# One transformer layer with sparse attention, pooling, gated FFN and embedding gate

A Trainium2 kernel in Tile, and a series of changes to it. Each change is traced through the code, then its result is given.

The kernel runs one layer in three phases: `phase_project` forms q, k, v and a pooling branch, `phase_attention` computes near and strided far attention for eight heads, and `phase_rest` does the output projection, a convolutional gated FFN, a gated embedding and a final norm. Weights and the activations they multiply are split into a `hi` and a `lo` part of type `F32R`, and `mm3` accumulates three of their products in PSUM. Norm statistics go through `rms_scale`, `spread_prep`, which builds two scaled identities (`dg`), and `spread`, which broadcasts them over partitions. Tiles live in ring slots per tag, and results between phases pass through DRAM tiles such as `g.qh`, `g.mh` and `g.wd`. Tile orders the engines by semaphores, TensorE keeps program order under `tc.manual_schedule`, and a `Ticker` places delayed work between matmul groups.

## The inputs

The reference program's inputs, by name, type and shape:

~~~text
x: float32 [1, 2048, 1024]
p: float32 [1, 1, 2048, 256]
ln_mix: float32 [1, 1024]
w_in: float32 [1, 1024, 2048]
pool_w: float32 [1, 4, 128, 128]
pool_scale: float32 [1, 512]
w_out: float32 [1, 1024, 1024]
ln_ffn: float32 [1, 1024]
w_up: float32 [1, 1024, 5632]
conv_w: float32 [1, 3, 5632]
conv_b: float32 [1, 5632]
w_down: float32 [1, 2816, 1024]
ln_ple: float32 [1, 1024]
w_ple_gate: float32 [1, 1024, 1024]
w_ple: float32 [1, 256, 1024]
ln_final: float32 [1024]
~~~

## The kernel

This version passes the check below.

~~~python
import math
from contextlib import ExitStack
import concourse.bass as bass
import concourse.tile as tile
from concourse import mybir
from concourse.masks import make_identity
from concourse._compat import with_exitstack
F32 = mybir.dt.float32
F32R = mybir.dt.float32r
AF = mybir.ActivationFunctionType
ALU = mybir.AluOpType
PSUM = bass.MemoryType.PSUM
DRAM = bass.MemoryType.DRAM
P = 128
D = 1024
KD = D // P
S = 2048
H = 8
DH = 64
NPAIR = H // 2
FF = 2816
NF = FF // P
CH = 512
NCH = S // CH
NQ = S // P
PLE = 256
KP = PLE // P
EPS = 1e-6
BIG = 3.0e38
QSCALE = -(DH ** -0.5)
WINDOWS = (2, 4, 8, 16)
V_MIX, V_FFN, V_PLE, V_FIN = 0, 8, 16, 24
V_PS = 32
V_CW = 36
V_CB = V_CW + 3 * 2 * NF
V_N = V_CB + 2 * NF
class Shared:
    pass
def fp(ap):
    return ap.bitcast(F32)
def rdma(nc, dst, src):
    nc.sync.dma_start(fp(dst) if dst.dtype == F32R else dst, fp(src) if src.dtype == F32R else src)
class Ticker:
    def __init__(self):
        self.todo = []
    def later(self, n, fn):
        self.todo.append([n, fn])
    def tick(self):
        due = []
        for e in self.todo:
            e[0] -= 1
            if e[0] <= 0:
                due.append(e)
        for e in due:
            self.todo.remove(e)
            e[1]()
    def flush(self):
        while self.todo:
            self.tick()
def split(nc, hi, lo, src, low=None):
    nc.scalar.copy(hi, src)
    (low or nc.gpsimd).tensor_tensor(lo, src, fp(hi), op=ALU.subtract)
def mm3(nc, ps, wh, wl, ah, al, first, last):
    nc.tensor.matmul(ps, wh, ah, start=first, stop=False)
    nc.tensor.matmul(ps, wh, al, start=False, stop=False)
    nc.tensor.matmul(ps, wl, ah, start=False, stop=last)
def rms_scale(nc, g, st, acc, n=CH):
    nj = n // P
    for j in range(nj):
        nc.tensor.matmul(st[:, j : j + 1], acc[:, j * P : (j + 1) * P], g.ones, start=True, stop=True)
    ms = g.tiny.tile([P, 4], F32, tag="ms", bufs=2, name="ms")
    nc.scalar.activation(ms[:, :nj], st[:, :nj], AF.Identity, bias=g.eps, scale=1.0 / D)
    pw = g.tiny.tile([P, 4], F32, tag="pw", bufs=8, name="pw")
    nc.gpsimd.tensor_tensor(pw[:, :nj], ms[:, :nj], g.mhalf[:, :nj], op=ALU.pow)
    return pw
def spread_prep(nc, g, pool, pw, n=CH):
    nj = n // P
    ph = g.tiny.tile([P, 4], F32R, tag="ph", bufs=2, name="ph")
    pl = g.tiny.tile([P, 4], F32, tag="pl", bufs=2, name="pl")
    nc.vector.tensor_copy(ph[:, :nj], pw[:, :nj])
    nc.vector.tensor_tensor(pl[:, :nj], pw[:, :nj], fp(ph[:, :nj]), op=ALU.subtract)
    dgs = []
    for part in (fp(ph), pl):
        dg = g.f32r_tile(pool).rearrange("p (a b) -> p a b", a=4)
        nc.vector.tensor_tensor(
            dg[:, :nj],
            g.ident[:, None, :].to_broadcast([P, nj, P]),
            part[:, :nj, None].to_broadcast([P, nj, P]),
            op=ALU.mult,
        )
        dgs.append(dg)
    return dgs
def spread(nc, pool, g, bc, dgs, n=CH):
    nj = n // P
    for i, dg in enumerate(dgs):
        nc.tensor.matmul(bc[:, :n], g.onesr, dg[:, :nj].rearrange("p a b -> p (a b)"), start=i == 0, stop=i == 1)
    if pool is None:
        return bc
    inv = pool.tile([P, CH], F32, tag="inv", bufs=1, name="inv")
    nc.scalar.copy(inv[:, :n], bc[:, :n])
    return inv
def add_square(nc, pool, acc, src, first, nsq=1):
    n = src.shape[-1]
    if first:
        nc.scalar.activation(acc[:, :n], src, AF.Square)
    else:
        sq = pool.tile([P, CH], F32, tag="sq", bufs=nsq, name="sq")
        nc.scalar.activation(sq[:, :n], src, AF.Square)
        nc.vector.tensor_tensor(acc[:, :n], acc[:, :n], sq[:, :n], op=ALU.add)
def normed(nc, g, hi, lo, src, inv, col, eng=None):
    gain = g.vec[:, col : col + 1]
    (eng or nc.vector).tensor_tensor(src, src, inv, op=ALU.mult)
    nc.scalar.activation(hi, src, AF.Copy, scale=gain)
    nc.vector.scalar_tensor_tensor(lo, src, gain, fp(hi), op0=ALU.mult, op1=ALU.subtract)
def phase_project(tc, g, xT, w_in, pool_w, rcnt):
    nc = tc.nc
    tk = g.ticker
    NZ, NV = 6, 3
    chunks = [(0, 256), (256, 256)] + [(t, CH) for t in range(CH, S, CH)]
    with ExitStack() as ctx:
        wres = ctx.enter_context(tc.tile_pool(name="a_w", bufs=1, reuse_waits="tile"))
        sb = ctx.enter_context(tc.tile_pool(name="a_sb", bufs=1, reuse_waits="tile"))
        psum = ctx.enter_context(tc.tile_pool(name="a_ps", bufs=6, space=PSUM, reuse_waits="tile"))
        psum1 = ctx.enter_context(tc.tile_pool(name="a_ps1", bufs=1, space=PSUM, reuse_waits="tile"))
        def small(name):
            return sb.tile([P, CH], F32, tag="raw", bufs=3, name=name)
        def zt(name):
            return sb.tile([P, CH], F32R, tag="z", bufs=NZ, name=name)
        g.f32r_tile = lambda pool: pool.tile([P, CH], F32R, tag="z", bufs=NZ, name="dg")
        def load_w(pool, grp, k, tag, bufs, low=None):
            raw = small(f"wr{grp}_{k}")
            nc.sync.dma_start(raw, w_in[k * P : (k + 1) * P, grp * 512 : (grp + 1) * 512])
            hi = pool.tile([P, 512], F32R, tag=tag + "h", bufs=bufs, name=f"wh{grp}_{k}")
            lo = pool.tile([P, 512], F32R, tag=tag + "l", bufs=bufs, name=f"wl{grp}_{k}")
            split(nc, hi, lo, raw, low)
            return hi, lo
        pw_h = sb.tile([P, 4, P], F32R, tag="pwh", name="pw_h")
        pw_l = sb.tile([P, 4, P], F32R, tag="pwl", name="pw_l")
        rc = sb.tile([P, 4, 16], F32, tag="rc", name="rc")
        tails = [sb.tile([P, 15], F32, tag=f"tail{q}", name=f"tail{q}") for q in range(4)]
        held = {}
        def squares(c):
            t0, n = chunks[c]
            st = Shared()
            st.n, st.xs = n, []
            st.acc = sb.tile([P, CH], F32, tag="acc", name="acc")
            for k in range(KD):
                xk = sb.tile([P, CH], F32, tag="x", bufs=KD, name=f"x{c}_{k}")
                nc.sync.dma_start(xk[:, :n], xT[k, :, t0 : t0 + n])
                st.xs.append(xk)
                add_square(nc, sb, st.acc, xk[:, :n], k == 0, 1)
            return st
        def scale(st):
            pw = rms_scale(nc, g, psum1.tile([P, CH], F32, tag="st", name="st"), st.acc, st.n)
            st.dgs = spread_prep(nc, g, sb, pw, st.n)
        def spread_(st):
            st.inv = spread(nc, None, g, psum1.tile([P, CH], F32, tag="st", name="bc"), st.dgs, st.n)
            st.hn = []
        def norm_k(st, k):
            hi = sb.tile([P, CH], F32R, tag="hnh", bufs=KD, name=f"hnh{k}")
            lo = sb.tile([P, CH], F32R, tag="hnl", bufs=KD, name=f"hnl{k}")
            n = st.n
            normed(nc, g, hi[:, :n], lo[:, :n], st.xs[k][:, :n], st.inv[:, :n], V_MIX + k)
            st.hn.append((hi[:, :n], lo[:, :n]))
        cur = squares(0)
        scale(cur)
        spread_(cur)
        for k in range(KD):
            norm_k(cur, k)
        raw = small("pw_raw")
        nc.gpsimd.dma_start(raw.rearrange("p (a b) -> p a b", a=4), pool_w)
        split(nc, pw_h.rearrange("p a b -> p (a b)"), pw_l.rearrange("p a b -> p (a b)"), raw)
        nc.gpsimd.dma_start(rc, rcnt)
        for c, (t0, n) in enumerate(chunks):
            cs = slice(t0, t0 + n)
            final = c == len(chunks) - 1
            nxt = None
            for gi, grp in enumerate((0, 1, 2, 3) if not final else (0, 1, 3, 2)):
                if gi == 1 and not final:
                    nxt = squares(c + 1)
                if gi == 2 and not final:
                    tk.later(2, lambda st=nxt: scale(st))
                    tk.later(5, lambda st=nxt: spread_(st))
                nt = 4 if grp != 2 else n // P
                ps = [psum.tile([P, CH], F32, tag="b1", name=f"z{c}_{grp}_{j}") for j in range(nt)]
                for k in range(KD):
                    low = nc.vector if n < CH and k % 2 else nc.gpsimd
                    if grp < 3:
                        if c == 0:
                            held[grp, k] = load_w(wres, grp, k, f"w{grp}", KD, low)
                        wh, wl = held[grp, k]
                    else:
                        wh, wl = load_w(sb, grp, k, "wu", 3, low)
                    ah, al = cur.hn[k]
                    for j in range(nt):
                        js = slice(j * P, (j + 1) * P)
                        if grp == 2:
                            mm3(nc, ps[j], ah[:, js], al[:, js], wh, wl, k == 0, k == KD - 1)
                        else:
                            mm3(nc, ps[j][:, :n], wh[:, js], wl[:, js], ah, al, k == 0, k == KD - 1)
                    tk.tick()
                    if gi == 3 and not final:
                        norm_k(nxt, k)
                for j in range(nt):
                    pj = ps[j][:, :n]
                    if grp == 0:
                        hi, lo = zt("qh")[:, :n], zt("ql")[:, :n]
                        nc.scalar.activation(hi, pj, AF.Copy, scale=QSCALE)
                        nc.vector.scalar_tensor_tensor(lo, pj, QSCALE, fp(hi), op0=ALU.mult, op1=ALU.subtract)
                        rdma(nc, g.qh[j][:, cs], hi)
                        rdma(nc, g.ql[j][:, cs], lo)
                    elif grp == 1:
                        hi, lo = zt("kh")[:, :n], zt("kl")[:, :n]
                        nc.scalar.copy(hi, pj)
                        nc.vector.tensor_tensor(lo, pj, fp(hi), op=ALU.subtract)
                        rdma(nc, g.kh[j][:, cs], hi)
                        rdma(nc, g.kl[j][:, cs], lo)
                    elif grp == 2:
                        vt = sb.tile([P, H, 2, DH], F32R, tag="vt", bufs=NV, name="vt")
                        pv = ps[j].rearrange("p (h d) -> p h d", h=H)
                        nc.scalar.copy(vt[:, :, 0, :], pv)
                        nc.vector.tensor_tensor(vt[:, :, 1, :], pv, fp(vt[:, :, 0, :]), op=ALU.subtract)
                        (nc.gpsimd if final else nc.sync).dma_start(fp(g.vs[t0 // P + j]), fp(vt))
                    else:
                        pool_branch(nc, g, sb, psum1, c, j, pj, t0, n, tails[j], rc, pw_h, pw_l, zt, final)
            cur = nxt
        tk.flush()
def pool_branch(nc, g, sb, psum, c, q, ps, t0, n, tail, rc, pw_h, pw_l, zt, final):
    HALO = 15
    w = WINDOWS[q]
    cs = slice(t0, t0 + n)
    u = sb.tile([P, HALO + CH], F32, tag="u", bufs=3, name="u")
    if c == 0:
        nc.gpsimd.memset(u[:, :HALO], 0.0)
    else:
        nc.gpsimd.tensor_copy(u[:, :HALO], tail)
    nc.scalar.copy(u[:, HALO : HALO + n], ps)
    if not final:
        nc.gpsimd.tensor_copy(tail, u[:, n : n + HALO])
    def means():
        cur, first, have, i = u, 0, 1, 0
        while have < w:
            nxt = sb.tile([P, HALO + CH], F32, tag=("sa", "sb")[i % 2], name="ws")
            first += have
            nc.vector.tensor_tensor(
                nxt[:, first : HALO + n], cur[:, first : HALO + n], cur[:, first - have : HALO + n - have], op=ALU.add
            )
            cur, have, i = nxt, have * 2, i + 1
        dl = cur[:, HALO : HALO + n]
        uu = u[:, HALO : HALO + n]
        if c == 0:
            nc.vector.tensor_tensor(dl[:, :16], dl[:, :16], rc[:, q, :], op=ALU.mult)
            nc.vector.tensor_tensor(dl[:, :16], dl[:, :16], uu[:, :16], op=ALU.subtract)
            nc.vector.scalar_tensor_tensor(dl[:, 16:], dl[:, 16:], 1.0 / w, uu[:, 16:], op0=ALU.mult, op1=ALU.subtract)
        else:
            nc.vector.scalar_tensor_tensor(dl, dl, 1.0 / w, uu, op0=ALU.mult, op1=ALU.subtract)
        dh, dlo = zt("dh")[:, :n], zt("dl")[:, :n]
        split(nc, dh, dlo, dl, nc.vector)
        g.ticker.later(2, lambda: finish(dh, dlo))
    def finish(dh, dlo):
        py = psum.tile([P, CH], F32, tag="py", name="py")[:, :n]
        mm3(nc, py, pw_h[:, q, :], pw_l[:, q, :], dh, dlo, True, True)
        sc = g.vec[:, V_PS + q : V_PS + q + 1]
        hi, lo = zt("mh")[:, :n], zt("ml")[:, :n]
        nc.scalar.activation(hi, py, AF.Copy, scale=sc)
        nc.vector.scalar_tensor_tensor(lo, py, sc, fp(hi), op0=ALU.mult, op1=ALU.subtract)
        nc.gpsimd.dma_start(fp(g.mh[4 + q][:, cs]), fp(hi))
        nc.gpsimd.dma_start(fp(g.ml[4 + q][:, cs]), fp(lo))
    if q == 0:
        means()
    else:
        g.ticker.later(2 * q, means)
def phase_attention(tc, g, mx, near_b, far_b):
    nc = tc.nc
    NS = H * NQ
    with ExitStack() as ctx:
        sb = ctx.enter_context(tc.tile_pool(name="b_sb", bufs=1, reuse_waits="tile"))
        ps_s = ctx.enter_context(tc.tile_pool(name="b_s", bufs=1, space=PSUM, reuse_waits="tile"))
        ps_t = ctx.enter_context(tc.tile_pool(name="b_t", bufs=2, space=PSUM, reuse_waits="tile"))
        ps_o = ctx.enter_context(tc.tile_pool(name="b_o", bufs=1, space=PSUM, reuse_waits="tile"))
        heads, steps, groups, pairs = {}, {}, {}, {}
        def load_qk(h):
            t = heads[h] = Shared()
            pr, e = h // 2, h % 2
            rows = slice(DH * e, DH * e + DH)
            t.qhh = sb.tile([P, S], F32R, tag="qhh", bufs=2, name=f"qhh{h}")
            t.qll = sb.tile([P, S], F32R, tag="qll", bufs=2, name=f"qll{h}")
            t.ks = sb.tile([P, S], F32R, tag="ks", bufs=2, name=f"ks{h}")
            t.nb = sb.tile([P, 640], F32, tag="nb", bufs=2, name=f"nb{h}")
            t.fb = sb.tile([P, P], F32, tag="fb", bufs=2, name=f"fb{h}")
            for half in range(2):
                hs = slice(half * DH, half * DH + DH)
                rdma(nc, t.qhh[hs], g.qh[pr][rows, :])
                rdma(nc, t.ks[hs], (g.kh if half == 0 else g.kl)[pr][rows, :])
                rdma(nc, t.qll[hs], g.ql[pr][rows, :])
            nc.sync.dma_start(t.fb, far_b[h])
            nc.sync.dma_start(t.nb, near_b[h])
            t.qr = t.qhh.rearrange("p (i r) -> p r i", r=16)
            t.qlr = t.qll.rearrange("p (i r) -> p r i", r=16)
            t.kr = t.ks.rearrange("p (i r) -> p r i", r=16)
        def load_v(h):
            t = heads[h]
            vflat = g.vs.rearrange("n p h a d -> (n p) h (a d)")
            near_v = vflat.rearrange("(n p) h e -> p n h e", p=P)
            far_v = vflat.rearrange("(j r) h e -> j r h e", r=16)
            t.v1, t.v3 = [], []
            for q in range(4):
                v1 = sb.tile([P, 4, P], F32R, tag="v1", bufs=7, name=f"v1_{h}_{q}")
                v3 = sb.tile([P, 4, P], F32R, tag="v3", bufs=6, name=f"v3_{h}_{q}")
                rdma(nc, v1, near_v[:, 4 * q : 4 * q + 4, h, :])
                rdma(nc, v3, far_v[:, 4 * q : 4 * q + 4, h, :])
                t.v1.append(v1)
                t.v3.append(v3)
        def scores(s):
            h, n = divmod(s, NQ)
            if s % (2 * NQ) == 0:
                pt = pairs[h // 2] = Shared()
                pt.st1 = mx.tile([P, 2, 2, NQ], F32, tag="st1", bufs=2, name="st1")
                pt.st3 = mx.tile([P, 2, 2, 16], F32, tag="st3", bufs=2, name="st3")
                pt.s1 = mx.tile([P, S], F32, tag="s1", bufs=2, name="s1")
                pt.s3 = mx.tile([P, 16, P], F32, tag="s3", bufs=2, name="s3")
            t, pt, e = heads[h], pairs[h // 2], h % 2
            nb = min(n, 4) + 1
            w = nb * P
            k0 = (n + 1 - nb) * P
            ss = ps_s.tile([P, 1024], F32, tag="s", name="ss")
            if nb == 1:
                sv = ss[:, None, 512:640]
                parts = [(ss[:, 512:640], k0, w)]
            else:
                sv = ss.rearrange("p (b x) -> p b x", b=2)[:, :, : w // 2]
                parts = [(sv[:, b, :], k0 + b * (w // 2), w // 2) for b in range(2)]
            qs = slice(n * P, (n + 1) * P)
            for qq, first in ((t.qhh, True), (t.qll, False)):
                for dst, c0, cw in parts:
                    nc.tensor.matmul(dst, qq[:, qs], t.ks[:, c0 : c0 + cw], start=first, stop=not first, skip_group_check=True)
            fv = ss[:, 384:512]
            nc.tensor.matmul(fv, t.qr[:, n, :], t.kr[:, n, :], start=True, stop=False, skip_group_check=True)
            nc.tensor.matmul(fv, t.qlr[:, n, :], t.kr[:, n, :], start=False, stop=True, skip_group_check=True)
            tt = sb.tile([P, 768], F32, tag="tt", bufs=2, name="tt")
            nbp = len(parts)
            bias = t.nb[:, 640 - w :].rearrange("p (b x) -> p b x", b=nbp)
            nm1 = pt.st1[:, 0, e, n : n + 1]
            nm3 = pt.st3[:, 0, e, n : n + 1]
            nc.vector.tensor_tensor_reduce(
                tt[:, 640 - w : 640].rearrange("p (b x) -> p b x", b=nbp), sv, bias, 1.0, BIG, ALU.add, ALU.min, nm1
            )
            nc.vector.tensor_tensor_reduce(tt[:, 640:], fv, t.fb, 1.0, BIG, ALU.add, ALU.min, nm3)
            ee = sb.tile([P, 768], F32, tag="ee", bufs=2, name="ee")
            nc.scalar.activation(
                ee[:, 640 - w : 640], tt[:, 640 - w : 640], AF.Exp, bias=nm1, scale=-1.0, accum_out=pt.st1[:, 1, e, n : n + 1]
            )
            nc.scalar.activation(
                ee[:, 640:], tt[:, 640:], AF.Exp, bias=nm3, scale=-1.0, accum_out=pt.st3[:, 1, e, n : n + 1]
            )
            st = steps[s] = Shared()
            st.ee, st.nb = ee, nb
        def turn(s):
            st = steps[s]
            st.tp = ps_t.tile([P, 1024], F32, tag="t", name="tp")
            for b in range(5 - st.nb, 6):
                bs = slice(b * P, (b + 1) * P)
                nc.tensor.transpose(st.tp[:, bs], st.ee[:, bs], g.ident)
        def high(s):
            if s % 4 == 0:
                gr = groups[s // 4] = Shared()
                gr.h = sb.tile([P, 24, P], F32R, tag="pth", bufs=2, name="pth")
                gr.l = sb.tile([P, 24, P], F32R, tag="ptl", bufs=2, name="ptl")
            gr, st = groups[s // 4], steps[s]
            m = s % 4
            b0, b1 = 6 * m + 5 - st.nb, 6 * m + 6
            st.src = st.tp[:, (5 - st.nb) * P : 6 * P]
            st.dh = gr.h[:, b0:b1, :].rearrange("p a b -> p (a b)")
            st.dl = gr.l[:, b0:b1, :].rearrange("p a b -> p (a b)")
            nc.scalar.copy(st.dh, st.src)
        def low(s):
            st = steps.pop(s)
            nc.vector.tensor_tensor(st.dl, st.src, fp(st.dh), op=ALU.subtract)
        def near_pv(gi, kbs):
            gr, t, q0 = groups[gi], heads[gi // 4], 4 * (gi % 4)
            for kb in kbs:
                if q0 + kb < 0:
                    continue
                lo_m, hi_m = max(0, kb), min(3, kb + 4)
                b0, b1 = 5 * lo_m + kb + 4, 5 * hi_m + kb + 4
                kt = q0 + kb
                last = kb == 3
                for pt in (gr.h, gr.l):
                    nc.tensor.matmul(
                        gr.o1[:, lo_m * P : (hi_m + 1) * P],
                        t.v1[kt // 4][:, kt % 4, :],
                        pt[:, b0 : b1 + 1 : 5, :],
                        start=(kb == 0 and pt is gr.h),
                        stop=(last and pt is gr.l),
                        skip_group_check=True,
                    )
        def far_pv(gi, ms):
            gr, t = groups[gi], heads[gi // 4]
            for m in ms:
                dst = gr.o3[:, m * P : (m + 1) * P]
                vv = t.v3[gi % 4][:, m, :]
                nc.tensor.matmul(dst, vv, gr.h[:, 6 * m + 5, :], start=True, stop=False, skip_group_check=True)
                nc.tensor.matmul(dst, vv, gr.l[:, 6 * m + 5, :], start=False, stop=True, skip_group_check=True)
        def halves_sum(dst, o, e, copy, tail):
            ev = sb.tile([P, CH], F32, tag="ev", bufs=3, name="ev")
            copy(ev, o)
            ot = sb.tile([P, CH], F32, tag="ot", bufs=2, name="ot")
            mine = slice(DH * e, DH * e + DH)
            other = slice(DH * (1 - e), DH * (1 - e) + DH)
            (nc.scalar if tail else nc.sync).dma_start(ot[mine], ev[other])
            nc.gpsimd.tensor_tensor(dst, ev[mine], ot[mine], op=ALU.add)
        def values(gi, part):
            gr = groups[gi]
            h, q = divmod(gi, 4)
            pt, e = pairs[h // 2], h % 2
            mine = slice(DH * e, DH * e + DH)
            if part == 0:
                gr.o1 = ps_o.tile([P, CH], F32, tag="o1", name="o1")
                near_pv(gi, (0, -4))
            elif part == 1:
                gr.o3 = ps_o.tile([P, CH], F32, tag="o3", name="o3")
                near_pv(gi, (-1, -3))
                far_pv(gi, (0,))
            elif part == 2:
                near_pv(gi, (-2, 1))
                far_pv(gi, (1,))
            else:
                near_pv(gi, (2, 3))
                far_pv(gi, (2, 3))
                halves_sum(pt.s1[mine, q * CH : (q + 1) * CH], gr.o1, e, nc.scalar.copy, gi >= 30)
        def values_end(gi):
            gr = groups.pop(gi)
            h, q = divmod(gi, 4)
            pt, e = pairs[h // 2], h % 2
            mine = slice(DH * e, DH * e + DH)
            halves_sum(pt.s3[mine, 4 * q : 4 * q + 4, :].rearrange("p r i -> p (r i)"), gr.o3, e, nc.vector.tensor_copy, gi >= 30)
        with tc.manual_schedule(engines={mybir.EngineType.PE, mybir.EngineType.DVE, mybir.EngineType.Activation}):
            load_qk(0)
            load_v(0)
            for s in range(NS + 10):
                if s < NS:
                    h, n = divmod(s, NQ)
                    if n == 3 and h + 1 < H:
                        load_qk(h + 1)
                    if n == 14 and h + 1 < H:
                        load_v(h + 1)
                    scores(s)
                if 0 <= s - 1 < NS:
                    turn(s - 1)
                v = s - 6
                if 0 <= v < NS:
                    values(v // 4, v % 4)
                if 0 <= s - 1 < NS:
                    high(s - 1)
                if 0 <= s - 2 < NS:
                    low(s - 2)
                v = s - 10
                if 0 <= v < NS and v % 4 == 0:
                    values_end(v // 4)
                for pr in range(NPAIR):
                    base = (pr + 1) * 2 * NQ
                    if s == base + 2:
                        mix_stats(nc, g, mx, ps_o, pr, pairs[pr])
                    if s == base + 8:
                        mix_weights(nc, g, mx, pr, pairs[pr])
                    for c in range(NCH):
                        if s == base + 11 + 5 * c:
                            mix_products(nc, g, mx, pr, pairs[pr], c)
                        if s == base + 15 + 5 * c:
                            mix_store(nc, g, mx, pr, pairs[pr], c)
    return pairs[NPAIR - 1]
def mix_stats(nc, g, sb, psum, pr, pt):
    tp = psum.tile([P, CH], F32, tag="o3", name="tps")
    nc.tensor.transpose(tp[:64, :P], pt.st1.rearrange("p a e n -> p (a e n)"), g.ident)
    sx = sb.tile([64, P], F32, tag="sx", name="sx")
    nc.vector.tensor_copy(sx, tp[:64, :P])
    nc.sync.dma_start(g.std[pr], sx)
    pt.sn = sb.tile([P, 2, 2, 16], F32, tag="sn", name="sn")
    nc.sync.dma_start(
        pt.sn.rearrange("p a e r -> p (a e) r"),
        g.std[pr].rearrange("(ae n) q -> ae (n q)", n=NQ).rearrange("ae (i r) -> i ae r", r=16),
    )
def mix_weights(nc, g, sb, pr, pt):
    sn, st3 = pt.sn, pt.st3
    def sm(name):
        return sb.tile([P, 2, 16], F32, tag=name, name=name)
    lo = sm("lo")
    nc.vector.tensor_tensor(lo, sn[:, 0], st3[:, 0], op=ALU.min)
    wts = sb.tile([P, 2, 2, 16], F32, tag="wts", name="wts")
    ex = sb.tile([P, 2, 2, 16], F32, tag="ex", name="ex")
    nc.gpsimd.tensor_tensor(ex[:, 0], lo, sn[:, 0], op=ALU.subtract)
    nc.gpsimd.tensor_tensor(ex[:, 1], lo, st3[:, 0], op=ALU.subtract)
    nc.scalar.activation(wts, ex, AF.Exp)
    d1, d3 = sm("d1"), sm("d3")
    nc.gpsimd.tensor_tensor(d1, wts[:, 0], sn[:, 1], op=ALU.mult)
    nc.gpsimd.tensor_tensor(d3, wts[:, 1], st3[:, 1], op=ALU.mult)
    nc.gpsimd.tensor_tensor(d1, d1, d3, op=ALU.add)
    rs = sm("rs")
    nc.vector.reciprocal(rs, d1)
    for a in range(2):
        nc.gpsimd.tensor_tensor(wts[:, a], wts[:, a], rs, op=ALU.mult)
    nc.sync.dma_start(
        g.wd[pr].rearrange("ae (i r) -> i ae r", r=16), wts.rearrange("p a e r -> p (a e) r")
    )
def mix_products(nc, g, sb, pr, pt, c):
    cs = slice(c * CH, (c + 1) * CH)
    eng = nc.gpsimd if pr < NPAIR - 1 else nc.vector
    wb = []
    for a in range(2):
        w = sb.tile([P, CH], F32, tag=f"wb{a}", bufs=1, name=f"wb{a}")
        nc.sync.dma_start(
            w, g.wd[pr][2 * a : 2 * a + 2, None, cs].to_broadcast([2, DH, CH])
        )
        wb.append(w)
    m1 = sb.tile([P, CH], F32, tag="m1", bufs=1, name="m1")
    m3 = sb.tile([P, CH], F32, tag="m3", bufs=1, name="m3")
    eng.tensor_tensor(m1, pt.s1[:, cs], wb[0], op=ALU.mult)
    eng.tensor_tensor(
        m3.rearrange("p (i r) -> p i r", r=16),
        pt.s3.rearrange("p r i -> p i r")[:, c * 32 : c * 32 + 32, :],
        wb[1].rearrange("p (i r) -> p i r", r=16),
        op=ALU.mult,
    )
    eng.tensor_tensor(m1, m1, m3, op=ALU.add)
    pt.m1 = m1
def mix_store(nc, g, sb, pr, pt, c):
    cs = slice(c * CH, (c + 1) * CH)
    eng = nc.gpsimd if pr < NPAIR - 1 else nc.vector
    hi = sb.tile([P, CH], F32R, tag="ah", bufs=1, name="ah")
    lo = sb.tile([P, CH], F32R, tag="al", bufs=1, name="al")
    nc.vector.tensor_copy(hi, pt.m1)
    eng.tensor_tensor(lo, pt.m1, fp(hi), op=ALU.subtract)
    rdma(nc, g.mh[pr][:, cs], hi)
    rdma(nc, g.ml[pr][:, cs], lo)
def phase_rest(tc, g, mxs, mx, last_pair, xT, pT, w_out, w_up, w_down, w_gate, w_ple, outT):
    nc = tc.nc
    tk = g.ticker
    NW = 6
    with ExitStack() as ctx:
        sb = ctx.enter_context(tc.tile_pool(name="c_sb", bufs=1, reuse_waits="tile"))
        ps2 = ctx.enter_context(tc.tile_pool(name="c_ps2", bufs=2, space=PSUM, reuse_waits="tile"))
        psum = ctx.enter_context(tc.tile_pool(name="c_ps1", bufs=4, space=PSUM, reuse_waits="tile"))
        def bank(name):
            return psum.tile([P, CH], F32, tag="b1", name=name)
        def bank2(name):
            return ps2.tile([P, 1024], F32, tag="b2", name=name)
        def load_w(src, name, low=None):
            raw = sb.tile([P, 1024], F32, tag="raw", bufs=2, name="r" + name)
            nc.sync.dma_start(raw, src)
            hi = sb.tile([P, 1024], F32R, tag="wh", bufs=NW, name="h" + name)
            lo = sb.tile([P, 1024], F32R, tag="wl", bufs=NW, name="l" + name)
            split(nc, hi, lo, raw, low)
            return hi, lo
        def load_w2(pool, src, name, low=None):
            raw = sb.tile([P, 1024], F32, tag="raw", bufs=2, name="r" + name)
            nc.sync.dma_start(raw, src)
            hi = pool.tile([P, 1024], F32R, tag="xh", bufs=2, name="h" + name)
            lo = pool.tile([P, 1024], F32R, tag="xl", bufs=2, name="l" + name)
            split(nc, hi, lo, raw, low)
            return hi, lo
        g.f32r_tile = lambda pool: pool.tile([P, CH], F32R, tag="dg", bufs=2, name="dg")
        def new_acc():
            return sb.tile([P, CH], F32, tag="acc", bufs=2, name="acc")
        hn2 = {}
        rows = lambda w, k: w[k * P : (k + 1) * P, :]
        cctx = ExitStack()
        cb = cctx.enter_context(tc.tile_pool(name="c_c", bufs=1, reuse_waits="tile"))
        ks = [4, 5, 6, 7, 0, 1, 2, 3]
        wo = {}
        for i, k in enumerate(ks):
            low = nc.vector if i % 2 else nc.gpsimd
            wo[k] = load_w(rows(w_out, k), f"wo{k}", low) if i < NW else load_w2(cb, rows(w_out, k), f"wo{k}", low)
        hnp = None
        def hn_tiles(c, k):
            hi = hnp.tile([P, CH], F32R, tag="hnh", bufs=16, name=f"hnh{c}_{k}")
            lo = hnp.tile([P, CH], F32R, tag="hnl", bufs=16, name=f"hnl{c}_{k}")
            return hi, lo
        def load_mix(c, k):
            cs = slice(c * CH, (c + 1) * CH)
            mh = cb.tile([P, CH], F32R, tag="mh", bufs=8, name=f"mh{c}_{k}")
            ml = cb.tile([P, CH], F32R, tag="ml", bufs=8, name=f"ml{c}_{k}")
            rdma(nc, mh, g.mh[k][:, cs])
            rdma(nc, ml, g.ml[k][:, cs])
            return mh, ml
        def out_norm(c, acc, hs):
            def one():
                g.pw[c] = rms_scale(nc, g, bank2("st"), acc)
                if c < 2:
                    dgs = spread_prep(nc, g, sb, g.pw[c])
                    tk.later(3, lambda: two(dgs))
            def two(dgs):
                inv = spread(nc, sb, g, bank2("bc"), dgs)
                for k in range(KD):
                    hn2[c, k] = hn_tiles(c, k)
                    normed(nc, g, *hn2[c, k], hs[k], inv, V_FFN + k)
            tk.later(2, one)
        for c in range(NCH):
            cs = slice(c * CH, (c + 1) * CH)
            split_at = 7 if c == 0 else 8
            mix = {k: load_mix(c, k) for k in ks[:split_at]}
            acc = new_acc()
            hs, xs = [], []
            pss = []
            def part(grp, kk):
                for k in kk:
                    for j in range(4):
                        js = slice((4 * grp + j) * P, (4 * grp + j + 1) * P)
                        mm3(nc, pss[grp][j], wo[k][0][:, js], wo[k][1][:, js], *mix[k], k == ks[0], k == ks[-1])
                    tk.tick()
            def begin(grp):
                if grp == 0:
                    pss.append([bank(f"o{c}_{j}") for j in range(4)])
                else:
                    two = [bank2(f"o{c}_{4 + 2 * j}") for j in range(2)]
                    pss.append([two[j // 2][:, (j % 2) * CH : (j % 2 + 1) * CH] for j in range(4)])
                for j in range(4):
                    x = cb.tile([P, CH], F32, tag="xh1", bufs=10, name=f"xc{c}")
                    nc.sync.dma_start(x, xT[4 * grp + j, :, cs])
                    xs.append(x)
            def end(grp):
                for j in range(4):
                    jj = 4 * grp + j
                    nc.vector.tensor_tensor(xs[jj], pss[grp][j], xs[jj], op=ALU.add)
                    nc.scalar.dma_start(g.h1[jj][:, cs], xs[jj])
                    add_square(nc, sb, acc, xs[jj], jj == 0)
                    hs.append(xs[jj])
            if c == 0:
                for grp in range(2):
                    begin(grp)
                    part(grp, ks[:7])
                for cc in range(NCH):
                    mix_products(nc, g, mx, NPAIR - 1, last_pair, cc)
                    mix_store(nc, g, mx, NPAIR - 1, last_pair, cc)
                mxs.close()
                hnp = ctx.enter_context(tc.tile_pool(name="c_hn", bufs=1, side="right", reuse_waits="tile"))
                mix[ks[7]] = load_mix(c, ks[7])
                for grp in range(2):
                    part(grp, ks[7:])
                    end(grp)
            else:
                for grp in range(2):
                    begin(grp)
                    part(grp, ks)
                    end(grp)
            out_norm(c, acc, hs)
        tk.flush()
        cctx.close()
        fctx = ExitStack()
        fb = fctx.enter_context(tc.tile_pool(name="c_f", bufs=1, reuse_waits="tile"))
        halo = fb.tile([P, 2 * NF, 2], F32, tag="halo", name="halo")
        order = []
        groups = [(f, f + 1) for f in range(0, NF, 2)]
        for half in range(2):
            for gi, fs in enumerate(groups):
                order += [("u", half, wh * NF + f) for f in fs for wh in range(2)]
                if gi > 0:
                    order += [("d", half, f) for f in groups[gi - 1]]
            order += [("d", half, f) for f in groups[-1]]
        order += [("g", 0, k) for k in range(NW)]
        units, nload = {}, [0]
        def ahead(n):
            while nload[0] < min(n, len(order)):
                kind, half, i = key = order[nload[0]]
                src = {"u": lambda: w_up[i], "d": lambda: rows(w_down, i), "g": lambda: rows(w_gate, i)}[kind]()
                units[key] = load_w(src, f"{kind}{half}_{i}")
                nload[0] += 1
        used = [0]
        def unit(*key):
            used[0] += 1
            ahead(used[0] + 3)
            return units.pop(key)
        def conv(dst, ps, f, half):
            cw = [g.vec[:, V_CW + 2 * NF * i + f : V_CW + 2 * NF * i + f + 1] for i in range(3)]
            cb_ = g.vec[:, V_CB + f : V_CB + f + 1]
            W = 1024
            nc.scalar.activation(dst, ps, AF.Identity, bias=cb_, scale=cw[2])
            nc.vector.scalar_tensor_tensor(dst[:, 1:], ps[:, : W - 1], cw[1], dst[:, 1:], op0=ALU.mult, op1=ALU.add)
            nc.vector.scalar_tensor_tensor(dst[:, 2:], ps[:, : W - 2], cw[0], dst[:, 2:], op0=ALU.mult, op1=ALU.add)
            if half == 0:
                nc.vector.tensor_copy(halo[:, f, :], ps[:, W - 2 : W])
            else:
                hl = halo[:, f, :]
                nc.vector.scalar_tensor_tensor(dst[:, 0:1], hl[:, 1:2], cw[1], dst[:, 0:1], op0=ALU.mult, op1=ALU.add)
                nc.vector.scalar_tensor_tensor(dst[:, 0:2], hl, cw[0], dst[:, 0:2], op0=ALU.mult, op1=ALU.add)
        def up(f, half, first):
            pss = [bank2(f"up{half}_{f}_{w}") for w in range(2)]
            ws = [None, None]
            turns = [(w, c) for c in range(2) for w in range(2)] if first else [(w, c) for w in range(2) for c in range(2)]
            ys = []
            for w, c in turns:
                if ws[w] is None:
                    ws[w] = unit("u", half, w * NF + f)
                wh, wl = ws[w]
                for k in range(KD):
                    ksl = slice(k * P, (k + 1) * P)
                    mm3(nc, pss[w][:, c * CH : (c + 1) * CH], wh[:, ksl], wl[:, ksl], *hn2[2 * half + c, k], k == 0, k == KD - 1)
                tk.tick()
                if c == 1:
                    y = fb.tile([P, 1024], F32, tag="y", bufs=3, name="y")
                    conv(y, pss[w], w * NF + f, half)
                    ys.append(y)
            nc.scalar.activation(ys[0], ys[0], AF.Silu)
            nc.vector.tensor_tensor(ys[0], ys[0], ys[1], op=ALU.mult)
            ah = fb.tile([P, 1024], F32R, tag="ah", bufs=3, name="ah")
            al = fb.tile([P, 1024], F32R, tag="al", bufs=3, name="al")
            split(nc, ah, al, ys[0])
            return ah, al
        def down(fs, acts, hs, half, done=None):
            wd = [unit("d", half, f) for f in fs]
            for c in range(2):
                for j in range(KD):
                    js = slice(j * P, (j + 1) * P)
                    ps = bank("dn")
                    for i in range(len(fs)):
                        a = [z[:, c * CH : (c + 1) * CH] for z in acts[i]]
                        mm3(nc, ps, wd[i][0][:, js], wd[i][1][:, js], *a, i == 0, i == len(fs) - 1)
                    nc.vector.tensor_tensor(hs[c][j], hs[c][j], ps, op=ALU.add)
                    if done:
                        done(c, j)
                    if j % 4 == 3:
                        tk.tick()
        def renorm(pw, src, cs, key, col, n=CH):
            dgs = spread_prep(nc, g, sb, pw, n)
            inv = spread(nc, sb, g, bank("bc"), dgs, n)
            for k in range(KD):
                hn2[key, k] = hn_tiles(key, k)
                tmp = fb.tile([P, CH], F32, tag="nt", bufs=2, name="nt")
                nc.scalar.dma_start(tmp, src[k][:, cs])
                normed(nc, g, *hn2[key, k], tmp, inv, col + k, nc.gpsimd)
        def chunk(c):
            return slice(c * CH, (c + 1) * CH)
        for half in range(2):
            hs = [[], []]
            prev = None
            for gi, fs in enumerate(groups):
                acts = [up(f, half, gi == 0 and f == 0) for f in fs]
                if gi == 0:
                    for c in range(2):
                        for j in range(KD):
                            ht = fb.tile([P, CH], F32, tag="h", bufs=16, name=f"h{half}_{c}_{j}")
                            nc.sync.dma_start(ht, g.h1[j][:, chunk(2 * half + c)])
                            hs[c].append(ht)
                if gi == len(groups) - 1:
                    if half == 0:
                        for c in range(2, 4):
                            renorm(g.pw[c], g.h1, chunk(c), c, V_FFN)
                    else:
                        renorm(g.pw[4], g.h2, chunk(0), 4, V_PLE)
                if prev is not None:
                    down(*prev, hs, half)
                prev = (fs, acts)
            accs = [new_acc(), new_acc()]
            def done(c, j):
                add_square(nc, sb, accs[c], hs[c][j], j == 0)
                nc.scalar.dma_start(g.h2[j][:, chunk(2 * half + c)], hs[c][j])
                if j == KD - 1:
                    def fin(row=4 + 2 * half + c, acc=accs[c]):
                        g.pw[row] = rms_scale(nc, g, bank("st"), acc)
                    tk.later(1, fin)
            down(*prev, hs, half, done)
        tk.flush()
        fctx.close()
        db = ctx.enter_context(tc.tile_pool(name="c_d", bufs=1, reuse_waits="tile"))
        ahead(len(order))
        wg = [units.pop(("g", 0, k)) for k in range(NW)]
        wg += [load_w2(db, rows(w_gate, k), f"wg{k}") for k in range(NW, KD)]
        wp = []
        for k in range(KP):
            raw = sb.tile([P, 1024], F32, tag="raw", bufs=2, name="rwp")
            nc.sync.dma_start(raw, rows(w_ple, k))
            hi = db.tile([P, 1024], F32R, tag="wph", bufs=2, name="wph")
            lo = db.tile([P, 1024], F32R, tag="wpl", bufs=2, name="wpl")
            split(nc, hi, lo, raw)
            wp.append((hi, lo))
        pieces = [(0, CH, 0, 4), (CH, CH, 0, 5), (2 * CH, CH, 0, 6), (3 * CH, CH, 0, 7)]
        def norm3(i):
            t0, n, off, row = pieces[i]
            dgs = spread_prep(nc, g, sb, g.pw[row])
            inv = spread(nc, sb, g, bank2("bc"), dgs)
            for k in range(KD):
                hn2[row, k] = hn_tiles(row, k)
                tmp = db.tile([P, CH], F32, tag="nt", bufs=3, name="nt")
                nc.sync.dma_start(tmp, g.h2[k][:, t0 : t0 + n])
                normed(nc, g, *hn2[row, k], tmp, inv, V_PLE + k)
        for i, (t0, n, off, row) in enumerate(pieces):
            cs = slice(t0, t0 + n)
            pp = []
            for k in range(KP):
                raw = db.tile([P, CH], F32, tag="nt", bufs=3, name="praw")
                nc.sync.dma_start(raw, pT[k, :, cs])
                hi = db.tile([P, CH], F32R, tag="pph", bufs=2, name="pph")
                lo = db.tile([P, CH], F32R, tag="ppl", bufs=2, name="ppl")
                split(nc, hi, lo, raw)
                pp.append((hi, lo))
            acc = new_acc()
            hs = []
            for j in range(KD):
                js = slice(j * P, (j + 1) * P)
                ht = db.tile([P, CH], F32, tag="h3", bufs=11, name="h3")
                nc.sync.dma_start(ht, g.h2[j][:, cs])
                hs.append(ht)
                gp = bank("gp")
                for k in range(KD):
                    mm3(nc, gp, wg[k][0][:, js], wg[k][1][:, js], *hn2[row, k], k == 0, k == KD - 1)
                pl = bank("pl")
                for k in range(KP):
                    mm3(nc, pl, wp[k][0][:, js], wp[k][1][:, js], *pp[k], k == 0, k == KP - 1)
                tk.tick()
                sg = db.tile([P, CH], F32, tag="sg", bufs=2, name="sg")
                nc.scalar.activation(sg, gp, AF.Sigmoid)
                nc.vector.tensor_tensor(sg, sg, pl, op=ALU.mult)
                nc.vector.tensor_tensor(ht, ht, sg, op=ALU.add)
                add_square(nc, sb, acc, ht, j == 0)
                if j == 1 and i + 1 < len(pieces):
                    norm3(i + 1)
            def one(acc=acc, hs=hs, cs=cs):
                dgs = spread_prep(nc, g, sb, rms_scale(nc, g, bank2("st"), acc))
                tk.later(1, lambda: two(dgs, hs, cs))
            def two(dgs, hs, cs):
                inv = spread(nc, sb, g, bank2("bc"), dgs)
                for j in range(KD):
                    gain = g.vec[:, V_FIN + j : V_FIN + j + 1]
                    nc.vector.scalar_tensor_tensor(hs[j], hs[j], gain, inv, op0=ALU.mult, op1=ALU.mult)
                    nc.scalar.dma_start(outT[j, :, cs], hs[j])
            tk.later(1, one)
        tk.flush()
@with_exitstack
def tile_layer(ctx, tc, xT, pT, vec, w_in, pool_w, w_out, w_up, w_down, w_gate, w_ple, near_b, far_b, rcnt, outT, upto=9):
    nc = tc.nc
    g = Shared()
    cst = ctx.enter_context(tc.tile_pool(name="cst", bufs=1))
    dr = ctx.enter_context(tc.tile_pool(name="dr", bufs=1, space=DRAM))
    g.ident = cst.tile([P, P], F32, tag="ident", name="ident")
    make_identity(nc, g.ident)
    g.ones = cst.tile([P, 1], F32, tag="ones", name="ones")
    nc.gpsimd.memset(g.ones, 1.0)
    g.onesr = cst.tile([P, P], F32R, tag="onesr", name="onesr")
    nc.vector.tensor_copy(g.onesr, g.ones.to_broadcast([P, P]))
    g.tiny = ctx.enter_context(tc.tile_pool(name="tiny", bufs=1))
    g.pw = {}
    g.mhalf = cst.tile([P, 4], F32, tag="mhalf", name="mhalf")
    nc.gpsimd.memset(g.mhalf, -0.5)
    g.eps = cst.tile([P, 1], F32, tag="eps", name="eps")
    nc.gpsimd.memset(g.eps, EPS)
    g.vec = cst.tile([P, V_N], F32, tag="vec", name="vec")
    nc.sync.dma_start(g.vec, vec)
    def per(n, shape, dt, name):
        return [dr.tile(shape, dt, tag=f"{name}{i}", name=f"{name}{i}") for i in range(n)]
    g.qh = per(NPAIR, [P, S], F32R, "qh")
    g.ql = per(NPAIR, [P, S], F32R, "ql")
    g.kh = per(NPAIR, [P, S], F32R, "kh")
    g.kl = per(NPAIR, [P, S], F32R, "kl")
    g.vs = dr.tile([NQ, P, H, 2, DH], F32R, tag="vs", name="vs")
    g.mh = per(KD, [P, S], F32R, "mh")
    g.ml = per(KD, [P, S], F32R, "ml")
    g.std = per(NPAIR, [64, P], F32, "std")
    g.wd = per(NPAIR, [4, S], F32, "wd")
    g.h1 = per(KD, [P, S], F32, "h1")
    g.h2 = per(KD, [P, S], F32, "h2")
    g.ticker = Ticker()
    with tc.manual_schedule(engines={mybir.EngineType.PE}):
        phase_project(tc, g, xT, w_in, pool_w, rcnt)
        if upto > 1:
            mxs = ExitStack()
            mx = mxs.enter_context(tc.tile_pool(name="b_mx", bufs=1, side="right", reuse_waits="tile"))
            last = phase_attention(tc, g, mx, near_b, far_b)
            if upto > 2:
                phase_rest(tc, g, mxs, mx, last, xT, pT, w_out, w_up, w_down, w_gate, w_ple, outT)
            else:
                mxs.close()
    return g
_INS = ["xT", "pT", "vec", "w_in", "pool_w", "w_out", "w_up", "w_down", "w_gate", "w_ple", "near_b", "far_b", "rcnt"]
def _layout(i):
    import numpy as np
    c = np.ascontiguousarray
    f = np.float32
    def cols(a):
        return c(np.asarray(a).reshape(-1, P).T)
    near = np.full((H, P, 640), BIG, f)
    far = np.full((H, P, P), BIG, f)
    qi = np.arange(P)[:, None]
    dn = 512 + qi - np.arange(640)[None]
    one = (dn >= 0) & (dn <= 128)
    two = (dn >= 0) & (dn <= 512) & (dn % 4 == 0)
    df = 16 * (qi - np.arange(P)[None])
    for h in range(H):
        sl = 2.0 ** (-8.0 * (h + 1) / H)
        b = sl * dn - np.where(one & two, math.log(2.0), 0.0)
        near[h] = np.where(one | two, b, BIG).astype(f)
        far[h] = np.where(df >= 0, sl * df, BIG).astype(f)
    t = np.arange(16)
    rc = np.stack([1.0 / np.minimum(t + 1, w) for w in WINDOWS]).astype(f)
    return {
        "xT": c(np.asarray(i["x"])[0].T).reshape(KD, P, S),
        "pT": c(np.asarray(i["p"])[0, 0].T).reshape(KP, P, S),
        "vec": c(
            np.concatenate(
                [cols(i[n]) for n in ("ln_mix", "ln_ffn", "ln_ple", "ln_final", "pool_scale", "conv_w", "conv_b")], axis=1
            )
        ),
        "w_in": c(np.asarray(i["w_in"])[0]),
        "pool_w": c(np.asarray(i["pool_w"])[0].transpose(1, 0, 2)),
        "w_out": c(np.asarray(i["w_out"])[0]),
        "w_up": c(np.asarray(i["w_up"])[0].reshape(KD, P, 2 * NF, P).transpose(2, 1, 0, 3).reshape(2 * NF, P, D)),
        "w_down": c(np.asarray(i["w_down"])[0]),
        "w_gate": c(np.asarray(i["w_ple_gate"])[0]),
        "w_ple": c(np.asarray(i["w_ple"])[0]),
        "near_b": near,
        "far_b": far,
        "rcnt": c(np.broadcast_to(rc[None], (P, 4, 16))),
    }
def kernel(**inputs):
    import numpy as np
    import concourse.bacc as bacc
    from concourse.bass_utils import run_bass_kernel_spmd
    nc = bacc.Bacc("TRN2", target_bir_lowering=False, num_devices=1)
    laid = _layout(inputs)
    arrays, args = {}, []
    for name in _INS:
        a = laid[name]
        arrays[f"in_{name}_dram"] = a
        args.append(nc.dram_tensor(f"in_{name}_dram", a.shape, mybir.dt.from_np(a.dtype), kind="ExternalInput").ap())
    out = nc.dram_tensor("out_0_dram", (KD, P, S), F32, kind="ExternalOutput").ap()
    with tile.TileContext(nc) as tc:
        tile_layer(tc, *args, out)
    r = run_bass_kernel_spmd(nc, [arrays], core_ids=[0])
    return np.ascontiguousarray(r.results[0]["out_0_dram"].reshape(D, S).T)[None]
~~~

## The check

Each version is built for the chip and then run in the instruction-level simulator with its race detector on. The run must end, and the outputs must be finite and agree with the reference within bounds. A version can fail by a data race (a PSUM bank conflict among them), a semaphore race, a deadlock, NaN or inf, wrong values, a read of memory that it has not written, or a refusal by the build. The simulator fills memory that was never written with NaN and refuses most reads of bytes that still belong to an earlier tile. Tile gives a tile its slot at its first write; tiles of one tag take their slots in the order in which the code first writes them, while other ready work may be reordered; a deadlock over slots is found when the kernel is built.

## Change 1, to the kernel above

~~~diff
--- before.py
+++ after.py
@@ -81,7 +81,7 @@
     nc.vector.tensor_tensor(pl[:, :nj], pw[:, :nj], fp(ph[:, :nj]), op=ALU.subtract)
     dgs = []
     for part in (fp(ph), pl):
-        dg = g.f32r_tile(pool).rearrange("p (a b) -> p a b", a=4)
+        dg = pool.tile([P, 4, P], F32R, tag="dg", bufs=2, name="dg")
         nc.vector.tensor_tensor(
             dg[:, :nj],
             g.ident[:, None, :].to_broadcast([P, nj, P]),
@@ -115,7 +115,6 @@
 def phase_project(tc, g, xT, w_in, pool_w, rcnt):
     nc = tc.nc
     tk = g.ticker
-    NZ, NV = 6, 3
     chunks = [(0, 256), (256, 256)] + [(t, CH) for t in range(CH, S, CH)]
     with ExitStack() as ctx:
         wres = ctx.enter_context(tc.tile_pool(name="a_w", bufs=1, reuse_waits="tile"))
@@ -125,14 +124,13 @@
         def small(name):
             return sb.tile([P, CH], F32, tag="raw", bufs=3, name=name)
         def zt(name):
-            return sb.tile([P, CH], F32R, tag="z", bufs=NZ, name=name)
-        g.f32r_tile = lambda pool: pool.tile([P, CH], F32R, tag="z", bufs=NZ, name="dg")
-        def load_w(pool, grp, k, tag, bufs, low=None):
+            return sb.tile([P, CH], F32R, tag="z", bufs=4, name=name)
+        def load_w(pool, grp, k, tag, bufs):
             raw = small(f"wr{grp}_{k}")
             nc.sync.dma_start(raw, w_in[k * P : (k + 1) * P, grp * 512 : (grp + 1) * 512])
             hi = pool.tile([P, 512], F32R, tag=tag + "h", bufs=bufs, name=f"wh{grp}_{k}")
             lo = pool.tile([P, 512], F32R, tag=tag + "l", bufs=bufs, name=f"wl{grp}_{k}")
-            split(nc, hi, lo, raw, low)
+            split(nc, hi, lo, raw)
             return hi, lo
         pw_h = sb.tile([P, 4, P], F32R, tag="pwh", name="pw_h")
         pw_l = sb.tile([P, 4, P], F32R, tag="pwl", name="pw_l")
@@ -184,13 +182,12 @@
                 nt = 4 if grp != 2 else n // P
                 ps = [psum.tile([P, CH], F32, tag="b1", name=f"z{c}_{grp}_{j}") for j in range(nt)]
                 for k in range(KD):
-                    low = nc.vector if n < CH and k % 2 else nc.gpsimd
                     if grp < 3:
                         if c == 0:
-                            held[grp, k] = load_w(wres, grp, k, f"w{grp}", KD, low)
+                            held[grp, k] = load_w(wres, grp, k, f"w{grp}", KD)
                         wh, wl = held[grp, k]
                     else:
-                        wh, wl = load_w(sb, grp, k, "wu", 3, low)
+                        wh, wl = load_w(sb, grp, k, "wu", 3)
                     ah, al = cur.hn[k]
                     for j in range(nt):
                         js = slice(j * P, (j + 1) * P)
@@ -216,7 +213,7 @@
                         rdma(nc, g.kh[j][:, cs], hi)
                         rdma(nc, g.kl[j][:, cs], lo)
                     elif grp == 2:
-                        vt = sb.tile([P, H, 2, DH], F32R, tag="vt", bufs=NV, name="vt")
+                        vt = sb.tile([P, H, 2, DH], F32R, tag="vt", bufs=3, name="vt")
                         pv = ps[j].rearrange("p (h d) -> p h d", h=H)
                         nc.scalar.copy(vt[:, :, 0, :], pv)
                         nc.vector.tensor_tensor(vt[:, :, 1, :], pv, fp(vt[:, :, 0, :]), op=ALU.subtract)
@@ -558,7 +555,6 @@
             lo = pool.tile([P, 1024], F32R, tag="xl", bufs=2, name="l" + name)
             split(nc, hi, lo, raw, low)
             return hi, lo
-        g.f32r_tile = lambda pool: pool.tile([P, CH], F32R, tag="dg", bufs=2, name="dg")
         def new_acc():
             return sb.tile([P, CH], F32, tag="acc", bufs=2, name="acc")
         hn2 = {}
~~~

The change gives the `dg` tiles of `spread_prep` their own two-slot tag, drops `g.f32r_tile`, cuts the `z` ring to four slots and leaves all `load_w` splits in `phase_project` to `nc.gpsimd`. Two things are to be checked: whether every `z` slot that `means`, `finish` and the q/k stores take is freed by work able to run first, and whether both `dg` tiles stay intact until `spread` reads them.

`z` tiles come in pairs: q and k pairs are released by `rdma` stores, a `dh`/`dl` pair by the `mm3` in its `finish`, an `mh`/`ml` pair by two `nc.gpsimd` stores. `means` runs at once for q = 0 and at ticks 2, 4, 6 for the rest; the `finish` calls run at ticks 2, 4, 6, 8. At tick 4, `means` of q = 2 precedes `finish` of q = 1: one `dh`/`dl` pair holds two slots, and the new pair takes the two freed by the stores of q = 0. `finish` then frees the older pair by its own matmuls before it writes `mh`. Four slots suffice, each released by earlier work.

`spread_prep` fills both `dg` slots on `nc.vector`. In `phase_project`, `scale` runs at tick 2 and `spread_` at tick 5 of the same group; the next `scale` is a chunk later. In `phase_rest`, `renorm` and `norm3` spread directly, `out_norm` spreads three ticks after its `spread_prep`, within the next chunk's `part(0, ks)`, and the final norm's `two` runs at the j = 1 tick, ahead of `norm3`. One pair is outstanding at a time. In `a_sb`, `z` gives up the 4 KiB that `dg` takes.

Verdict: it passes the check.

Result: the version passed the check.

## Change 2, on top of change 1

~~~diff
--- before.py
+++ after.py
@@ -772,12 +772,14 @@
         def norm3(i):
             t0, n, off, row = pieces[i]
             dgs = spread_prep(nc, g, sb, g.pw[row])
-            inv = spread(nc, sb, g, bank2("bc"), dgs)
-            for k in range(KD):
-                hn2[row, k] = hn_tiles(row, k)
-                tmp = db.tile([P, CH], F32, tag="nt", bufs=3, name="nt")
-                nc.sync.dma_start(tmp, g.h2[k][:, t0 : t0 + n])
-                normed(nc, g, *hn2[row, k], tmp, inv, V_PLE + k)
+            def rest():
+                inv = spread(nc, sb, g, bank2("bc"), dgs)
+                for k in range(KD):
+                    hn2[row, k] = hn_tiles(row, k)
+                    tmp = db.tile([P, CH], F32, tag="nt", bufs=3, name="nt")
+                    nc.sync.dma_start(tmp, g.h2[k][:, t0 : t0 + n])
+                    normed(nc, g, *hn2[row, k], tmp, inv, V_PLE + k)
+            tk.later(2, rest)
         for i, (t0, n, off, row) in enumerate(pieces):
             cs = slice(t0, t0 + n)
             pp = []
@@ -790,29 +792,53 @@
                 pp.append((hi, lo))
             acc = new_acc()
             hs = []
-            for j in range(KD):
+            def gate(k, j, gp):
                 js = slice(j * P, (j + 1) * P)
+                mm3(nc, gp, wg[k][0][:, js], wg[k][1][:, js], *hn2[row, k], k == 0, k == KD - 1)
+            def embed(j, pl):
+                js = slice(j * P, (j + 1) * P)
+                for k in range(KP):
+                    mm3(nc, pl, wp[k][0][:, js], wp[k][1][:, js], *pp[k], k == 0, k == KP - 1)
+            def close(j, gp, pl):
                 ht = db.tile([P, CH], F32, tag="h3", bufs=11, name="h3")
                 nc.sync.dma_start(ht, g.h2[j][:, cs])
                 hs.append(ht)
-                gp = bank("gp")
-                for k in range(KD):
-                    mm3(nc, gp, wg[k][0][:, js], wg[k][1][:, js], *hn2[row, k], k == 0, k == KD - 1)
-                pl = bank("pl")
-                for k in range(KP):
-                    mm3(nc, pl, wp[k][0][:, js], wp[k][1][:, js], *pp[k], k == 0, k == KP - 1)
-                tk.tick()
                 sg = db.tile([P, CH], F32, tag="sg", bufs=2, name="sg")
                 nc.scalar.activation(sg, gp, AF.Sigmoid)
                 nc.vector.tensor_tensor(sg, sg, pl, op=ALU.mult)
                 nc.vector.tensor_tensor(ht, ht, sg, op=ALU.add)
                 add_square(nc, sb, acc, ht, j == 0)
-                if j == 1 and i + 1 < len(pieces):
-                    norm3(i + 1)
+            if i == 0:
+                for grp in range(2):
+                    gps = [bank("gp") for _ in range(4)]
+                    for k in range(KD):
+                        for j in range(4):
+                            gate(k, 4 * grp + j, gps[j])
+                        if k % 2:
+                            tk.tick()
+                    two = [bank2("pl") for _ in range(2)]
+                    pls = [two[j // 2][:, (j % 2) * CH : (j % 2 + 1) * CH] for j in range(4)]
+                    for j in range(4):
+                        embed(4 * grp + j, pls[j])
+                    for j in range(4):
+                        close(4 * grp + j, gps[j], pls[j])
+                    if grp == 0:
+                        norm3(i + 1)
+            else:
+                for j in range(KD):
+                    gp = bank("gp")
+                    for k in range(KD):
+                        gate(k, j, gp)
+                    pl = bank("pl")
+                    embed(j, pl)
+                    tk.tick()
+                    close(j, gp, pl)
+                    if j == 2 and i + 1 < len(pieces):
+                        norm3(i + 1)
             def one(acc=acc, hs=hs, cs=cs):
                 dgs = spread_prep(nc, g, sb, rms_scale(nc, g, bank2("st"), acc))
-                tk.later(1, lambda: two(dgs, hs, cs))
-            def two(dgs, hs, cs):
+                tk.later(1, lambda: two_(dgs, hs, cs))
+            def two_(dgs, hs, cs):
                 inv = spread(nc, sb, g, bank2("bc"), dgs)
                 for j in range(KD):
                     gain = g.vec[:, V_FIN + j : V_FIN + j + 1]
~~~

The change defers the second half of `norm3` by two ticks and runs the first piece's gate matmuls k-outer over four banks, with `pl` in `bank2` halves. Two things are to be checked: whether `rest` fills `hn2` and consumes its `dg` pair before the next piece or `spread_prep` needs them, and whether each `b1` and `b2` slot is released by work ordered before its next writer.

In piece 0, `norm3(1)` follows the first group's `close` calls. The second group ticks after k = 1, 3, 5, 7, so `rest` runs after k = 3, inside piece 0. In later pieces `norm3` is called at j = 2 and `rest` runs at the tick of j = 4. `one` writes a `dg` pair at j = 0 and `two_` reads it at j = 1, before `norm3` writes the next pair, which `rest` reads at j = 4. One pair is outstanding at a time, and `hn2` is filled before its piece; the sixteen `hnh` slots hold two pieces of eight.

The four `gps` are the four `b1` slots, one bank each, so the interleaved `start` flags clear separate banks. The four `pls` are bank-sized halves of the two `b2` slots. `close` reads both kinds on Activation and DVE, coded before the second group's `bank("gp")`. `bc` in `rest` takes a `b2` slot freed by the first group's multiplies, and the `inv` copy frees it before the second group's `pl` tiles. No release waits on a later matmul.

Verdict: it passes the check.

Result: the version passed the check.

## Change 3, on top of change 1

~~~diff
--- before.py
+++ after.py
@@ -527,12 +527,13 @@
     lo = sb.tile([P, CH], F32R, tag="al", bufs=1, name="al")
     nc.vector.tensor_copy(hi, pt.m1)
     eng.tensor_tensor(lo, pt.m1, fp(hi), op=ALU.subtract)
-    rdma(nc, g.mh[pr][:, cs], hi)
-    rdma(nc, g.ml[pr][:, cs], lo)
+    q = nc.gpsimd if pr == NPAIR - 2 and c == NCH - 1 else nc.sync
+    q.dma_start(fp(g.mh[pr][:, cs]), fp(hi))
+    q.dma_start(fp(g.ml[pr][:, cs]), fp(lo))
 def phase_rest(tc, g, mxs, mx, last_pair, xT, pT, w_out, w_up, w_down, w_gate, w_ple, outT):
     nc = tc.nc
     tk = g.ticker
-    NW = 6
+    NW = 5
     with ExitStack() as ctx:
         sb = ctx.enter_context(tc.tile_pool(name="c_sb", bufs=1, reuse_waits="tile"))
         ps2 = ctx.enter_context(tc.tile_pool(name="c_ps2", bufs=2, space=PSUM, reuse_waits="tile"))
@@ -551,10 +552,11 @@
         def load_w2(pool, src, name, low=None):
             raw = sb.tile([P, 1024], F32, tag="raw", bufs=2, name="r" + name)
             nc.sync.dma_start(raw, src)
-            hi = pool.tile([P, 1024], F32R, tag="xh", bufs=2, name="h" + name)
-            lo = pool.tile([P, 1024], F32R, tag="xl", bufs=2, name="l" + name)
+            hi = pool.tile([P, 1024], F32R, tag="xh", bufs=3, name="h" + name)
+            lo = pool.tile([P, 1024], F32R, tag="xl", bufs=3, name="l" + name)
             split(nc, hi, lo, raw, low)
             return hi, lo
+        g.f32r_tile = lambda pool: pool.tile([P, CH], F32R, tag="dg", bufs=2, name="dg")
         def new_acc():
             return sb.tile([P, CH], F32, tag="acc", bufs=2, name="acc")
         hn2 = {}
~~~

The change sets `NW` to five, gives `load_w2` three slots, moves one `mix_store` pair of stores to `nc.gpsimd`, and assigns `g.f32r_tile` in `phase_rest`. Two things are to be checked: whether five `wh`/`wl` slots hold every weight in use plus those `ahead` prefetches, and whether the `nc.gpsimd` stores finish before `ah`/`al` are rewritten and `load_mix` reads `g.mh` and `g.ml`.

Each `unit` call raises `used[0]` and loads up to `used[0] + 3`. `up` reads one unit at a time, or two interleaved when `first`; `down` reads two interleaved. So two units in use and three prefetched make five, and load U + 3 takes the slot of unit U - 2, whose matmuls are already coded. For `w_out`, five weights go to `wh`/`wl` and three to `xh`/`xl`, which now has three slots; `w_gate` divides the same way. `c_sb` shrinks by 8 KiB while `c_c` and `c_d` grow by 8 KiB, so both totals stand. `g.f32r_tile` is not called.

The moved stores are those of pair 2, chunk 3, at s = 126. They read `ah` and `al`, one slot each, next written by `mix_store` for pair 3 in `phase_rest`. That write and the `load_mix` read of the DRAM tiles `g.mh[2]` and `g.ml[2]` both wait, through Tile's tracking, on the stores' completion semaphores. The Trainium skill's page "DMA: Bandwidth & Descriptors" states that the full increment means the data has landed. Both sides are viewed as `F32`, a plain copy.

Verdict: it passes the check.

Result: the version passed the check.

## Change 4, to the kernel above

~~~diff
--- before.py
+++ after.py
@@ -216,7 +216,7 @@
                         rdma(nc, g.kh[j][:, cs], hi)
                         rdma(nc, g.kl[j][:, cs], lo)
                     elif grp == 2:
-                        vt = sb.tile([P, H, 2, DH], F32R, tag="vt", bufs=NV, name="vt")
+                        vt = sb.tile([P, H, 2, DH], F32R, tag="vt", bufs=3, name="vt")
                         pv = ps[j].rearrange("p (h d) -> p h d", h=H)
                         nc.scalar.copy(vt[:, :, 0, :], pv)
                         nc.vector.tensor_tensor(vt[:, :, 1, :], pv, fp(vt[:, :, 0, :]), op=ALU.subtract)
@@ -558,7 +558,6 @@
             lo = pool.tile([P, 1024], F32R, tag="xl", bufs=2, name="l" + name)
             split(nc, hi, lo, raw, low)
             return hi, lo
-        g.f32r_tile = lambda pool: pool.tile([P, CH], F32R, tag="dg", bufs=2, name="dg")
         def new_acc():
             return sb.tile([P, CH], F32, tag="acc", bufs=2, name="acc")
         hn2 = {}
~~~

The change writes the `vt` slot count as a literal 3 and deletes the assignment of `g.f32r_tile` in `phase_rest`. Two things are to be checked: whether the `g.f32r_tile` that `spread_prep` finds in `phase_rest` returns a usable tile from the pool passed to it, and whether `c_sb` with that tile's tag and slot count fits SBUF beside `c_c`, `c_f`, `c_d` and `c_hn`.

The remaining assignment, in `phase_project`, is `g.f32r_tile = lambda pool: pool.tile([P, CH], F32R, tag="z", bufs=NZ, name="dg")`. The lambda takes its pool as an argument and keeps `NZ`, 6, from its closure. `spread_prep` in `phase_rest` passes it `c_sb`, so it returns a 2 KiB tile there, which `rearrange` splits into four blocks of 128. The tile is usable. `NV` is 3, so the `vt` literal alters nothing.

In KiB, `c_sb` holds `raw` 8, `wh` and `wl` 48, `acc` 4, `inv` 2, `sq` 2 and now six `z` slots, 12: together 76. `c_c` holds `xh` and `xl` 16, `mh` and `ml` 32, `xh1` 20: together 68. `c_hn` opens in chunk 0, before `cctx.close()`, and needs 32 for `hnh` and 32 for `hnl`. These three sum to 208, all that the Trainium skill's page "SBUF — State Buffer" leaves usable, and `cst` with `tiny` already takes 2.4. `c_f`, at 72.3, falls short too but opens later. `c_hn` cannot be placed.

Verdict: the build refuses it.

Result: the version was refused by the build.

~~~text
ValueError: Not enough space for pool "c_hn" with 64 kb per partition, max_allocated=0 in MemoryType.SB. There was 61.46875 kb per partition left
  Pool allocated at kernel.py:634
  line 924, in kernel: tile_layer(tc, *args, out)
~~~

## Change 5, to the kernel above

~~~diff
--- before.py
+++ after.py
@@ -184,13 +184,12 @@
                 nt = 4 if grp != 2 else n // P
                 ps = [psum.tile([P, CH], F32, tag="b1", name=f"z{c}_{grp}_{j}") for j in range(nt)]
                 for k in range(KD):
-                    low = nc.vector if n < CH and k % 2 else nc.gpsimd
                     if grp < 3:
                         if c == 0:
-                            held[grp, k] = load_w(wres, grp, k, f"w{grp}", KD, low)
+                            held[grp, k] = load_w(wres, grp, k, f"w{grp}", KD)
                         wh, wl = held[grp, k]
                     else:
-                        wh, wl = load_w(sb, grp, k, "wu", 3, low)
+                        wh, wl = load_w(sb, grp, k, "wu", 3)
                     ah, al = cur.hn[k]
                     for j in range(nt):
                         js = slice(j * P, (j + 1) * P)
@@ -558,7 +557,6 @@
             lo = pool.tile([P, 1024], F32R, tag="xl", bufs=2, name="l" + name)
             split(nc, hi, lo, raw, low)
             return hi, lo
-        g.f32r_tile = lambda pool: pool.tile([P, CH], F32R, tag="dg", bufs=2, name="dg")
         def new_acc():
             return sb.tile([P, CH], F32, tag="acc", bufs=2, name="acc")
         hn2 = {}
~~~

The change drops the `low` choice in `phase_project`, so every `load_w` split there subtracts on `nc.gpsimd`, and deletes the `g.f32r_tile` assignment in `phase_rest`. Two things are to be checked: whether the tiles `g.f32r_tile` then allocates for `spread_prep` in `phase_rest` fit SBUF beside the other pools, and whether each `lo` weight tile is complete before its `mm3` reads it.

With its assignment in `phase_rest` deleted, `g.f32r_tile` keeps the lambda of `phase_project`: tag `z`, `bufs=NZ`, with `NZ` = 6. Called with `c_sb`, it reserves six 2 KiB slots, 12 KiB, for the pair that `spread_prep` needs. `c_sb` then holds `raw` 8, `wh` and `wl` 48, `z` 12, `acc` 4, `inv` 2 and `sq` 2, which is 76 KiB. `c_c` holds `xh`/`xl` 16, `mh`/`ml` 32 and `xh1` 20, which is 68. While `c_c` is open, chunk 0 enters `c_hn`, sixteen slots each of `hnh` and `hnl`, 32 + 32. With 2.4 KiB for `cst` and `tiny` the total is 210.4, against 224 KiB less 16 KiB of descriptor scratch, 208. `c_hn` does not fit; `c_f` falls short as well, but opens after it.

The `load_w` splits are in order. `nc.scalar.copy` writes `hi`, `nc.gpsimd` reads `raw` and `hi`, both in SBUF, and writes `lo`, and Tile makes each `mm3` wait for that write. The build stops at the layout of `c_hn`.

Verdict: the build refuses it.

Result: the version was refused by the build.

~~~text
ValueError: Not enough space for pool "c_hn" with 64 kb per partition, max_allocated=0 in MemoryType.SB. There was 61.46875 kb per partition left
  Pool allocated at kernel.py:633
  line 923, in kernel: tile_layer(tc, *args, out)
~~~
